# A change to a kernel

A Trainium2 kernel in Tile. Each change is traced through the code before it is run; then its result is given, and at the end why.

## The inputs

From the reference program:

~~~python
D_MODEL = 1024
BATCH = 1
SEQ = 2048
DEPTH = 1
DEC_BATCH = 8
DEC_SEQ = 16
PAST_LEN = 128
CHUNK = 64
GDN_HEADS = 4
GDN_HEAD_DIM = 128
GDN_WIDTH = GDN_HEADS * GDN_HEAD_DIM
SC_WIDTH = D_MODEL - GDN_WIDTH
GDN_CONV = 4
SC_CONV = 3
D_FF = -(-8 * D_MODEL // (3 * 256)) * 256
EPS = 1e-6
OFF_QKV = 3 * GDN_WIDTH
OFF_Z = OFF_QKV + GDN_WIDTH
OFF_B = OFF_Z + GDN_HEADS
OFF_A = OFF_B + GDN_HEADS
OFF_SB = OFF_A + SC_WIDTH
OFF_SC = OFF_SB + SC_WIDTH
IN_DIM = OFF_SC + SC_WIDTH
kernel_name = 'hybrid_gdn_shortconv_stream_step'
_drawn_inputs = setup_inputs
def setup_inputs(seed: int = 0) -> dict:
    key = jax.random.key(seed)
    ks = jax.random.split(key, 24)
    f32 = jnp.float32
    def nrm(k, shape, scale):
        return jax.random.normal(k, shape, f32) * scale
    def gain(k, shape):
        return 1.0 + 0.02 * jax.random.normal(k, shape, f32)
    dt = jnp.exp(jax.random.uniform(ks[9], (DEPTH, GDN_HEADS), f32, np.log(1e-3), np.log(1e-1)))
    return {
        'x_prompt': nrm(ks[0], (BATCH, SEQ, D_MODEL), 1.0),
        'x_sample': nrm(ks[1], (DEC_BATCH, DEC_SEQ, D_MODEL), 1.0),
        'cache_gdn_conv': nrm(ks[2], (DEPTH, DEC_BATCH, GDN_CONV - 1, 3 * GDN_WIDTH), 1.0),
        'state_gdn': nrm(ks[3], (DEPTH, DEC_BATCH, GDN_HEADS, GDN_HEAD_DIM, GDN_HEAD_DIM), 0.05),
        'cache_sc_conv': nrm(ks[4], (DEPTH, DEC_BATCH, SC_CONV - 1, SC_WIDTH), 1.0),
        'norm_mix_pre': gain(ks[5], (DEPTH, D_MODEL)),
        'w_in': nrm(ks[6], (DEPTH, D_MODEL, IN_DIM), D_MODEL ** -0.5),
        'conv_qkv_w': nrm(ks[7], (DEPTH, GDN_CONV, 3 * GDN_WIDTH), GDN_CONV ** -0.5),
        'a_log': jnp.log(jax.random.uniform(ks[8], (DEPTH, GDN_HEADS), f32, 1.0, 16.0)),
        'dt_bias': dt + jnp.log(-jnp.expm1(-dt)),
        'gdn_norm_w': gain(ks[10], (DEPTH, GDN_HEAD_DIM)),
        'conv_sc_w': nrm(ks[11], (DEPTH, SC_CONV, SC_WIDTH), SC_CONV ** -0.5),
        'w_o': nrm(ks[12], (DEPTH, D_MODEL, D_MODEL), D_MODEL ** -0.5),
        'norm_mix_post': gain(ks[13], (DEPTH, D_MODEL)),
        'norm_ffn_pre': gain(ks[14], (DEPTH, D_MODEL)),
        'w_gate': nrm(ks[15], (DEPTH, D_MODEL, D_FF), D_MODEL ** -0.5),
        'w_up': nrm(ks[16], (DEPTH, D_MODEL, D_FF), D_MODEL ** -0.5),
        'w_down': nrm(ks[17], (DEPTH, D_FF, D_MODEL), D_FF ** -0.5),
        'norm_ffn_post': gain(ks[18], (DEPTH, D_MODEL)),
    }
def setup_inputs(seed=0):
    import zlib
    import numpy as np
    out = dict(_drawn_inputs(seed))
    spreads = {}
    factors = {'gdn_norm_w': 5.744, 'norm_mix_post': 3.327, 'norm_ffn_pre': 3.429, 'norm_ffn_post': 5.037}
    for name, (base, spread) in spreads.items():
        noise = np.random.default_rng([zlib.crc32(name.encode()), seed]).standard_normal(out[name].shape)
        drawn = base * np.exp(spread * noise) if base else spread * noise
        out[name] = __import__('jax').numpy.asarray(drawn.astype(out[name].dtype))
    for name, factor in factors.items():
        out[name] = (out[name] * factor).astype(out[name].dtype)
    return out
~~~

## The kernel

This version passes the check below. Parts that the changes do not touch are left out, as marked.

~~~python
from contextlib import ExitStack
import numpy as np
import concourse.bass as bass
import concourse.tile as tile
from concourse import mybir
from concourse._compat import with_exitstack
F32 = mybir.dt.float32
F32R = mybir.dt.float32r
BF16 = mybir.dt.bfloat16
AF = mybir.ActivationFunctionType
ALU = mybir.AluOpType
PSUM = bass.MemoryType.PSUM
DRAM = bass.MemoryType.DRAM
P = 128
D = 1024
KD = D // P
H = 4
DFF = 2816
NF = DFF // P
NT = 17
SAMPLE = 16
NS = 8
LS = 16
EPS = 1e-6
NEG = -1.0e30
GROUPS = [[0, 1, 2, 3], [4, 5, 6, 7], [8, 9, 10], [11, 12, 16], [13, 14, 15]]
PLACE = {t: (gi, i) for gi, g in enumerate(GROUPS) for i, t in enumerate(g)}
MAXT = max(len(g) for g in GROUPS)
W1 = MAXT * P
WF = max(W1, 2 * P + NS * (LS + 3))
RAWG = -1
# ... lines 32 to 40 stand in the diff
TLS = True
O_SPLIT = 7
NPD, NPT, NPG = 3, 2, 2
NR, NKV, NACC = 3, 2, 3
XKB = 4
NHX = 2
NWB = 12
NDA = 6
NDR = 4
NWE = 4
NSP = 2
NDQ = 12
NDW = 21
FGROUPS = [list(range(0, 6)), list(range(6, 12)), list(range(12, 17))]
FPLACE = {t: (gi, i) for gi, g in enumerate(FGROUPS) for i, t in enumerate(g)}
FCHUNKS = [range(0, 4), range(4, 8), range(8, 12), range(12, 16), range(16, 22)]
FCH = {f: (ch, kk) for ch, c in enumerate(FCHUNKS) for kk, f in enumerate(c)}
# ... lines 58 to 60 left out
def shape_constants():
# ... lines 62 to 66 left out
    same = (i[:, None] // LS) == (i[None, :] // LS)
# ... lines 68 to 71 left out
    c[:, 640:648] = (i[:, None] // LS) == np.arange(NS)[None, :]
# ... lines 73 to 76 left out
def kernel_body(
    ctx: ExitStack,
# ... lines 79 to 99 left out
):
    nc = tc.nc
    V, A, G, T = nc.vector, nc.scalar, nc.gpsimd, nc.tensor
# ... lines 103 to 105 left out
    mixs = [dram.tile([P, 4, len(g) * P], F32, name=f"mixs{gi}") for gi, g in enumerate(GROUPS)]
    wsplit = [dram.tile([P, 2, KD, P], F32, name=f"wsplit{j}") for j in range(28)]
    hTd = [dram.tile([P, KD, len(g) * P], F32, name=f"hTd{gi}") for gi, g in enumerate(FGROUPS)]
    partd = [[dram.tile([len(g) // 2, P, 7, len(c) // 2, P], F32, name=f"partd{gi}_{ch}") for ch, c in enumerate(FCHUNKS)]
             for gi, g in enumerate(FGROUPS)]
    lastd = [dram.tile([P, 2, len(c) // 2, P], F32, name=f"lastd{ch}") for ch, c in enumerate(FCHUNKS)]
# ... lines 112 to 124 left out
    def rstd(small, ss, n, scale, eps, tag):
        m = small.tile([P, n], F32, tag=tag[0] + "m", name=tag + "m")
        V.tensor_scalar(out=m, in0=ss, scalar1=scale, scalar2=eps, op0=ALU.mult, op1=ALU.add)
        r = small.tile([P, n], F32, tag=tag + "r", name=tag + "r")
        G.tensor_tensor(out=r, in0=m, in1=neghalf[:, :n], op=ALU.pow)
        return r
    def mm3(ps, pairs):
        n = len(pairs)
        for i, (l, r) in enumerate(pairs):
            T.matmul(ps, l, r, start=(i == 0), stop=(i == n - 1))
    ps_o, ps_a = ExitStack(), ExitStack()
    ps_p = ctx.enter_context(ExitStack())
    with ExitStack() as ph:
# ... lines 138 to 141 left out
        small = ph.enter_context(tc.tile_pool(name="small", bufs=2))
# ... lines 143 to 158 left out
        mark = {}
        early_w, early_m, last_stores = [], [], []
        inner = ph.enter_context(ExitStack())
        psg = inner.enter_context(tc.tile_pool(name="psg", bufs=NPG, space=PSUM))
        pso = inner.enter_context(tc.tile_pool(name="pso", bufs=8 - NPD - NPT - NPG, space=PSUM))
        hp = inner.enter_context(tc.tile_pool(name="hp", bufs=KD + NHX))
        wp = inner.enter_context(tc.tile_pool(name="wp", bufs=2))
        cp = inner.enter_context(tc.tile_pool(name="cp", bufs=2))
        h4 = lambda a: a.rearrange("p (h d) -> p h d", h=H)
        sl = lambda a: a.rearrange("p (s l) -> p s l", s=NS)
        def bc(a):
            return a.unsqueeze(2).broadcast_to([P, H, P])
        def xbuf():
            return cp.tile([P, W1], F32, tag="xk", name="xk", bufs=XKB)
        def diagonal(r, n):
            rg = xbuf()
            V.tensor_mul(rg[:, :n * P].rearrange("p (t i) -> p t i", t=n), ident.unsqueeze(1).broadcast_to([P, n, P]),
                         r.unsqueeze(2).broadcast_to([P, n, P]))
            return rg
        def spread(rg, n):
            c = n * P
            ps = tbank()
            T.matmul(ps[:, :c], ones, rg[:, :c], start=True, stop=True)
            rb = small.tile([P, W1], F32, tag="rb", name="rb")
            A.copy(rb[:, :c], ps[:, :c])
            return rb
        def split(xk, k, c, hi, lo):
            h = hp.tile([P, W1], F32R, tag="hi", name="hi")
            l = hp.tile([P, W1], F32R, tag="lo", name="lo")
            mark["hi"] = A.activation(h[:, :c], xk[:, :c], AF.Copy, scale=g_pre[:, k:k + 1])
            V.scalar_tensor_tensor(l[:, :c], xk[:, :c], g_pre[:, k:k + 1],
                                   h[:, :c].bitcast(F32), op0=ALU.mult, op1=ALU.subtract)
            hi.append(h)
            lo.append(l)
        def x_rows_load(tiles, i, nx):
            if not i:
                nx["ss"] = small.tile([P, 2 * MAXT], F32, tag="xss", name="xss")
                nx["hi"], nx["lo"], nx["xk"] = [], [], []
            nx["xt"] = []
            for q in range(2):
                xt = cp.tile([P, W1], F32, tag="x", name="xt")
                with tc.issue_after(wloads[-1].ins):
                    nc.sync.dma_start(out=xt, in_=x[tiles[i], :, q * 512:(q + 1) * 512])
                nx["xt"].append(xt)
        def x_rows(i, nx):
            for q, xt in enumerate(nx["xt"]):
                acc = nx["ss"][:, q * MAXT + i:q * MAXT + i + 1]
                with tc.issue_after(mark["A"].ins):
                    A.activation(xt, xt, AF.Square, accum_out=acc)
        def x_factors(tiles, nx):
# ... lines 209 to 211 left out
            nx["rg"] = diagonal(rstd(small, ss[:, :n], n, 1.0 / D, EPS, "x"), n)
        def x_spread(tiles, nx):
            nx["rb"] = spread(nx["rg"], len(tiles))
        def x_load(tiles, k, nx):
            c, (gi, _) = len(tiles) * P, PLACE[tiles[0]]
            xk = xbuf() if k < KD - 2 else cp.tile([P, W1], F32, tag="x", name="xt")
            o = sum(len(g) for g in GROUPS[:gi]) * P
            with tc.issue_after(wloads[-1].ins):
                nc.sync.dma_start(out=xk[:, :c], in_=xT[k, :, o:o + c])
            nx["xk"].append(xk)
        def x_norm(tiles, k, nx):
            c, xk = len(tiles) * P, nx["xk"][k]
            with tc.issue_after(mark["V"].ins):
                V.tensor_mul(xk[:, :c], xk[:, :c], nx["rb"][:, :c])
        def x_split(tiles, k, nx):
            split(nx["xk"][k], k, len(tiles) * P, nx["hi"], nx["lo"])
        wloads = []
        stores = []
        def weights(j, gi):
            w2 = wp.tile([P, 2, KD, P], F32R, tag="w2", name="w2", bufs=3)
            wh, wl = w2[:, 0], w2[:, 1]
            late = j % 4 == 3
            if not (gi <= late or (gi == RAWG and j % 2)):
                wloads.append(nc.sync.dma_start(out=w2.bitcast(F32), in_=wsplit[j]))
                while stores:
                    stores.pop()()
                return wh, wl
            wr = wp.tile([P, KD, P], F32, tag="wr", name="wr", bufs=2)
            parts = 1 if wloads else 2
            for q in range(parts):
                c = slice(KD // parts * q, KD // parts * (q + 1))
                wload = nc.sync.dma_start(out=wr[:, c], in_=w_in[j, :, c])
                mark["cast"] = A.copy(wh[:, c], wr[:, c])
                mark["rest"] = V.tensor_tensor(out=wl[:, c], in0=wr[:, c], in1=wh[:, c].bitcast(F32), op=ALU.subtract)
            wloads.append(wload)
            while stores and len(wloads) > 3:
                stores.pop(0)()
# ... lines 249 to 255 stand in the diff
                j, gi = order.pop(0)
                pending.append((j, *weights(j, gi)))
        def matmuls(ps, w, hi, lo, c, ks):
            wh, wl = w
            for k in ks:
                for l, r in ((wh, hi), (wh, lo), (wl, hi)):
                    T.matmul(ps[:, :c], l[:, k, :], r[k][:, :c], start=(k == 0 and r is hi and l is wh), stop=(k == KD - 1 and l is wl))
        def taps(acc, raw, w, n):
            for d in range(n - 1):
                r = V.scalar_tensor_tensor(acc, raw(d), w[:, d:d + 1], acc, op0=ALU.mult, op1=ALU.add)
            return r
        def evacuate(out, src, rb, a, b):
            if rb is None:
# ... lines 269 to 274 stand in the diff
            n = len(tiles)
            npr = sum(t != SAMPLE for t in tiles)
            c, pc = n * P, npr * P
            w = cw[:, ci, :]
            acc = cp.tile([P, WF], F32, tag="acc", name="acc", bufs=NACC)
            R = cp.tile([P, 3 + WF], F32, tag="R", name="R", bufs=NR)
            f = pc
            G.tensor_copy(R[:, 0:3], hist[:, ci, :])
            evacuate(R[:, 3:3 + pc], ps[:, :pc], rb, 0, pc)
            G.tensor_copy(hist[:, ci, :], R[:, pc:pc + 3])
            if npr < n:
                f = pc + NS * (3 + LS)
                Rs = segments(R, pc, 3, 3 + LS)
                V.tensor_copy(Rs[:, :, 0:3], cch[:, ci])
# ... lines 289 to 301 stand in the diff
                T.transpose(ps[:, i * P:(i + 1) * P], src[:, i * P:(i + 1) * P], ident)
            return ps, ps[:, :n * P].rearrange("p (t d) -> p t d", d=P)
        def sumsq(ps, n, ss, h):
            sq = cp.tile([P, W1], F32, tag="cs", name="sq")
            A.activation(sq[:, :n * P], ps[:, :n * P], AF.Square)
            V.tensor_reduce(out=ss[:, :4 * n].rearrange("p (t h) -> p h t", h=H)[:, h], in_=sq[:, :n * P].rearrange("p (t d) -> p t d", d=P),
                            axis=AX.X, op=ALU.add)
        def sm(nm, w=4 * MAXT):
            return small.tile([P, w], F32, tag=nm, name=nm)
        def finish_block(j, ps, g):
            tiles, n, rb = g["tiles"], g["n"], g["rb"]
            c = n * P
            pc = g["npr"] * P
            kind, h = BLOCKS[j]
            if kind == "k":
                o = gp.tile([P, W1], F32, tag="kT", name="kT", bufs=H)
                conv_qkv(tiles, 4 + h, ps, o, rb)
                g["kT"].append(o)
                def later():
                    tb, t3 = turned(o, n)
                    sumsq(tb, n, g["ssk"], h)
                    A.copy(g["kt"][:, h, :n], t3)
                return later
            if kind == "q":
                o = gp.tile([P, W1], F32, tag="qT", name="qT", bufs=H)
                conv_qkv(tiles, h, ps, o, rb)
                g["qT"].append(o)
                def later():
                    tb, _ = turned(o, n)
                    sumsq(tb, n, g["ssq"], h)
                return later
            if kind == "v":
                raw = cp.tile([P, W1], F32, tag="vraw", name="vraw", bufs=NKV)
                conv_qkv(tiles, 8 + h, ps, raw, rb)
                def later():
                    _, t3 = turned(raw, n)
                    for i in range(n):
                        A.activation(g["vt"][:, h, i], t3[:, i], AF.Copy, scale=g["rt"][:, 4 * i + h:4 * i + h + 1])
                return later
            if kind == "z":
                src = ps[:, :c]
                if rb is not None:
# ... lines 344 to 355 stand in the diff
                cs = g["cs"]
                g["acc"] = acc = cp.tile([P, WF], F32, tag="acc", name="acc", bufs=NACC)
                u = cp.tile([P, 3 + WF], F32, tag="R", name="u", bufs=NR)
                f = pc
                G.tensor_copy(u[:, 0:2], shist[:, h, :])
                V.tensor_mul(u[:, 2:2 + pc], cs[:, :pc], ps[:, :pc])
                G.tensor_copy(shist[:, h, :], u[:, pc:pc + 2])
                if pc < c:
                    f = pc + NS * (2 + LS)
                    us = segments(u, pc, 2, 2 + LS)
                    V.tensor_copy(us[:, :, 0:2], sch[:, h])
                    V.tensor_mul(us[:, :, 2:], v(cs), v(ps))
                    V.tensor_copy(sch[:, h], us[:, :, LS:LS + 2])
                mark["A"] = A.activation(acc[:, :f], u[:, 2:2 + f], AF.Copy, scale=w[:, 2:3])
                mark["V"] = taps(acc[:, :f], lambda d: u[:, d:d + f], w, 3)
            if kind == "B":
                acc = g["acc"]
                last = h == 3 and g["gi"] + 1 == len(GROUPS)
                yo = wk.tile([P, W1], F32, tag="ye", name="yo") if last else cp.tile([P, W1], F32, tag="cs", name="yo")
                V.tensor_mul(yo[:, :pc], acc[:, :pc], ps[:, :pc])
                if pc < c:
                    V.tensor_mul(v(yo), segments(acc, pc, 0, 2 + LS)[:, :, 2:], v(ps))
                if rb is not None:
                    V.tensor_mul(yo[:, :c], yo[:, :c], rb[:, :c])
                if last:
                    last_stores.append((mixs[g["gi"]][:, h, :], yo[:, :c]))
                else:
                    nc.scalar.dma_start(out=mixs[g["gi"]][:, h, :], in_=yo[:, :c])
        def gate_matmuls(hi, lo, n, ks=range(KD), ps=None):
            ps = ps or bank()
            for k in ks:
                for v in (hi, lo):
                    T.matmul(ps[:16, :n * P], wba[:, k, :], v[k][:, :n * P], start=(k == 0 and v is hi), stop=(k == KD - 1 and v is lo))
            return ps
        def gate_products(g, ps=None):
            n, c = g["n"], g["n"] * P
            ps = ps or gate_matmuls(g["hi"], g["lo"], n)
            bsb = xbuf()[:16]
            src = ps[:16, :c]
            if g["rb"] is not None:
                src = bsb[:, :c]
                V.tensor_mul(src, ps[:16, :c], g["rb"][:16, :c])
            A.activation(bsb[:, :c], src, AF.Identity, scale=gsct[:, 0:1], bias=gbia[:, 0:1])
            g["bsb"] = bsb
        def gate_rates(g):
            n, bsb = g["n"], g["bsb"]
            ps = bank()
            for i in range(n):
                T.transpose(ps[:, i * 16:(i + 1) * 16], bsb[:, i * P:(i + 1) * P], ident[:16, :16])
# ... lines 405 to 413 left out
            A.activation(e[:, :m], ab[:, :m], AF.Exp, scale=-1.0)
# ... lines 415 to 426 left out
        def gate_sums(g):
# ... lines 428 to 430 left out
            q = 4 * g["npr"]
            T.matmul(ps[:, 0:q], tri_p, gg[:, 0:q], start=True, stop=True)
            T.matmul(ps[:, 64:64 + q], ones, gg[:, 0:q], start=True, stop=True)
            if g["npr"] < n:
                T.matmul(ps[:, q:q + 4], tri_s, gg[:, q:q + 4], start=True, stop=True)
                T.matmul(ps[:, 64 + q:64 + q + 4], blk_s, gg[:, q:q + 4], start=True, stop=True)
# ... lines 437 to 440 left out
                T.matmul(ps[:, 128:128 + 4 * NS], ones, gs, start=True, stop=True)
# ... lines 442 to 444 left out
            with tc.issue_after(A.activation(tl[:, :m], tl[:, :m], AF.Exp).ins):
                A.activation(eG[:, :m], ps[:, :m], AF.Exp)
                A.activation(eL[:, :m], ps[:, 64:64 + m], AF.Exp)
                if g["npr"] < n:
# ... lines 449 to 451 left out
                A.activation(sb[:, :m].rearrange("p (t h) -> p t h", h=H), g["sp3"][:, :n, 0:4], AF.Exp, scale=-1.0)
# ... lines 453 to 455 left out
        def gate_decay(g):
# ... lines 457 to 459 left out
            T.transpose(ps[:m, :P], nG[:, :m], ident)
            rw = small.tile([4 * MAXT, P], F32, tag="rw", name="rw", bufs=1)
            V.tensor_scalar_mul(rw[:m], ps[:m, :P], -1.0)
            grow = dram.tile([4 * MAXT, P], F32, name=f"grow{g['gi']}")
# ... lines 464 to 466 left out
        def decay_mask(g, i):
            dt, nG, t = g["dt"], g["nG"], g["tiles"][i]
            with tc.issue_after(mark["V"].ins):
# ... lines 470 to 477 left out
        def key_norms(g):
# ... lines 479 to 481 left out
            G.tensor_tensor(out=rt[:, :m], in0=ssk[:, :m], in1=half[:, :m], op=ALU.pow)
# ... lines 483 to 486 left out
        def pair_keys(g, i):
            c = slice(i * P, (i + 1) * P)
            ps = bank()
            for h in range(H):
                T.matmul(ps[:, h * P:(h + 1) * P], g["kT"][h][:, c], g["kT"][h][:, c], start=True, stop=True)
            V.tensor_mul(AU[:, i], h4(ps), g["dt"][:, i])
        def pair_queries(g, i):
            c = slice(i * P, (i + 1) * P)
            ps = bank()
            for h in range(H):
                T.matmul(ps[:, h * P:(h + 1) * P], g["kT"][h][:, c], g["qT"][h][:, c], start=True, stop=True)
            V.tensor_mul(g["dt"][:, i], h4(ps), g["dt"][:, i])
        def solve_load(g):
            n = g["n"]
            As, Ts = (wk.tile([P, NS * (P + LS)], F32, tag=nm, name=nm) for nm in ("As", "Ts"))
            Ts = Ts[:, :512]
            with tc.issue_after(wloads[-1].ins):
                nc.sync.dma_start(out=Ts, in_=half_eye)
            pk = wk.tile([P, H, P], F32, tag="kl", name="pk").rearrange("p h c -> p (h c)").rearrange("p (i x) -> p i x", i=32)
            if n < MAXT:
                G.memset(pk, 0.0)
            if g["npr"] < n:
                G.memset(U[:, g["npr"]], 0.0)
            for b in range(4):
                r = slice(32 * b, 32 * b + 32)
                A.copy(pk[r, :, :4 * n], AU[r, :n, :, r].rearrange("p t h i -> p i (t h)"))
# ... lines 513 to 524 left out
        def solve_store(g):
            utd = wk.tile([P, NS * (P + LS)], F32, tag="As", name="utd")
# ... lines 527 to 530 left out
        def level_a(g):
            n, npr, ud, td = g["n"], g["npr"], g["ud"], g["td"]
            ps = bank()
            for i in range(npr):
                for h in range(H):
                    q = (4 * i + h) * 32
                    for b in (0, 64):
                        r1, r2 = slice(b, b + 32), slice(b + 32, b + 64)
                        T.matmul(ps[r2, q:q + 32], AU[r1, i, h, r2], td[r1, i, h, :], start=True, stop=True)
            xs = wk.tile([P, NS * (P + LS)], F32, tag="Ts", name="xs")[:, :1024].rearrange("p (t h c) -> p t h c", t=MAXT, h=H)
            for b in (32, 96):
                ins = A.copy(xs[b:b + 32, :npr, :, 0:32], ps[b:b + 32, 0:128 * npr].rearrange("p (t h c) -> p t h c", t=npr, h=H))
            with tc.issue_after(ins.ins):
                for b in range(2):
                    r = slice(32 * b, 32 * b + 32)
                    A.copy(AU[r, :npr, :, r], td[r, :npr])
                for b in range(4):
                    r = slice(32 * b, 32 * b + 32)
                    (V.tensor_copy if g["gi"] else A.copy)(U[r, :n, :, r], ud[r, :n])
            g["xs"] = xs
        def level_b(g):
            npr, ud, xs = g["npr"], g["ud"], g["xs"]
            ps = bank()
            for i in range(npr):
                for h in range(H):
                    q = (4 * i + h) * 32
                    for b in (0, 64):
                        r1, r2 = slice(b, b + 32), slice(b + 32, b + 64)
                        T.matmul(ps[r2, q:q + 32], ud[r2, i, h, :], xs[r2, i, h, 0:32], start=True, stop=True)
                        T.matmul(ps[r1, q:q + 32], xs[r2, i, h, 0:32], ud[r2, i, h, :], start=True, stop=True)
            p4 = lambda r: ps[r, 0:128 * npr].rearrange("p (t h c) -> p t h c", t=npr, h=H)
            for b in (0, 64):
                r1, r2 = slice(b, b + 32), slice(b + 32, b + 64)
                V.tensor_scalar_mul(U[r1, :npr, :, r2], p4(r1), -1.0)
                if b == 0:
                    V.tensor_scalar_mul(AU[r2, :npr, :, r1], p4(r2), -1.0)
            G.memset(AU[0:32, :npr, :, 32:64], 0.0)
        LO, HI = slice(0, 64), slice(64, 128)
        def halves(npr):
            return [(a, min(2, npr - a)) for a in range(0, npr, 2)]
        def level_c(g):
            xs = wk.tile([P, NS * (P + LS)], F32, tag="Ts", name="xs")[:, :1024].rearrange("p (t h c) -> p t h c", t=MAXT, h=H)
            for a, m in halves(g["npr"]):
                ps = bank()
                for i in range(m):
                    for h in range(H):
                        q = (4 * i + h) * 64
                        T.matmul(ps[HI, q:q + 64], AU[LO, a + i, h, HI], AU[LO, a + i, h, LO], start=True, stop=True)
                A.copy(xs[HI, a:a + m], ps[HI, 0:256 * m].rearrange("p (t h c) -> p t h c", t=m, h=H))
            g["xs"] = xs
        def level_d(g):
            xs = g["xs"]
            for a, m in halves(g["npr"]):
                ps = bank()
                for i in range(m):
                    for h in range(H):
                        q = (4 * i + h) * 64
                        T.matmul(ps[LO, q:q + 64], xs[HI, a + i, h, :], U[HI, a + i, h, HI], start=True, stop=True)
                V.tensor_scalar_mul(U[LO, a:a + m, :, HI], ps[LO, 0:256 * m].rearrange("p (t h c) -> p t h c", t=m, h=H), -1.0)
        def out_norm(g, i, o):
# ... lines 591 to 597 left out
            for h in range(H):
                A.activation(o[:, h], o[:, h], AF.Copy, scale=f[:, h:h + 1])
        def out_turn(g, i, o):
            ps = tbank()
            for h in range(H):
                T.transpose(ps[:, h * P:(h + 1) * P], o[:, h, :], ident)
            ot = wk.tile([P, H, P], F32, tag="ot", name="ot")
            V.scalar_tensor_tensor(ot, h4(ps), g_hd, g["sz"][:, :, i * P:(i + 1) * P], op0=ALU.mult, op1=ALU.mult)
            if i + 1 < g["npr"] or g["gi"] + 1 < len(GROUPS):
                nc.scalar.dma_start(out=mixo[g["tiles"][i]], in_=ot)
            else:
                last_stores.append((mixo[g["tiles"][i]], ot))
        def tail_keys(g, i):
            kl = wk.tile([P, H, P], F32, tag="kl", name="kl")
            for h in range(H):
                A.activation(kl[:, h], g["kt"][:, h, i], AF.Copy, scale=g["tl"][:, 4 * i + h:4 * i + h + 1])
            return kl
        def chunk(g, i):
# ... lines 616 to 618 left out
            for h in range(H):
                T.matmul(ps[:, h * P:(h + 1) * P], g["kT"][h][:, c], S[:, h, :], start=True, stop=True)
# ... lines 621 to 626 left out
            for h in range(H):
                T.matmul(ps[:, h * P:(h + 1) * P], g["qT"][h][:, c], S[:, h, :], start=True, stop=True)
            o = wk.tile([P, H, P], F32, tag="o", name="o", bufs=2)
            for h in range(H):
                A.activation(o[:, h], ps[:, h * P:(h + 1) * P], AF.Copy, scale=g["eG"][:, 4 * i + h:4 * i + h + 1])
# ... lines 632 to 634 left out
            for h in range(H):
                T.matmul(ps[:, h * P:(h + 1) * P], U[:, i, h, :], r[:, h, :], start=True, stop=True)
            yt = wk.tile([P, H, P], F32, tag="yt", name="yt")
            A.copy(yt, h4(ps))
            yield
            ps = bank()
            for h in range(H):
                T.matmul(ps[:, h * P:(h + 1) * P], kl[:, h, :], yt[:, h, :], start=True, stop=True)
# ... lines 643 to 648 left out
            for h in range(H):
                T.matmul(ps[:, h * P:(h + 1) * P], g["dt"][:, i, h, :], yt[:, h, :], start=True, stop=True)
# ... lines 651 to 656 left out
        def sample_start(g, i):
            kz, qz = (wk.tile([P, NS * (P + LS)], F32, tag=tg, name=nm).rearrange("p (s x) -> p s x", s=NS)
                      for tg, nm in (("As", "kz"), ("Ts", "qz")))
            G.memset(kz, 0.0)
            G.memset(qz, 0.0)
            kl = AU[:, MAXT - 1]
            G.tensor_tensor(out=kl, in0=g["kt"][:, :, i, :], in1=bc(g["tl"][:, 4 * i:4 * i + 4]), op=ALU.mult)
# ... lines 664 to 666 left out
        def sample_head(g, i, h):
# ... lines 668 to 672 left out
            G.tensor_copy(kz[:, :, 0:LS], sl(g["kT"][h][:, c]))
            G.tensor_copy(qz[:, :, 0:LS], sl(g["qT"][h][:, c]))
            yield
            ps = bank()
            for z, q in ((kz, 0), (qz, P)):
                f = z.rearrange("p s x -> p (s x)")
                for s in range(NS):
                    T.matmul(ps[:, q:q + P], f[:, s * P:(s + 1) * P], st[:, s, :], start=(s == 0), stop=(s == NS - 1))
# ... lines 681 to 685 left out
            T.matmul(ps[:, :P], U[:, i, h, :], r[:, h, :], start=True, stop=True)
            A.copy(yt[h], ps[:, :P])
            yield
            ps = bank()
            T.matmul(ps[:, :P], g["dt"][:, i, h, :], yt[h], start=True, stop=True)
            V.tensor_add(o[:, h, :], o[:, h, :], ps[:, :P])
            for q, ye in enumerate(smp["ye"]):
                V.tensor_mul(ye, yt[h].unsqueeze(1).broadcast_to([P, 4, P]), bc(smask[:, 4 * q:4 * q + 4]))
            yield
            for q, ye in enumerate(smp["ye"]):
                ps = bank()
                T.matmul(ps, kl[:, h, :], ye.rearrange("p s v -> p (s v)"), start=True, stop=True)
                sq = st[:, 4 * q:4 * q + 4, :]
                V.tensor_mul(sq, sq, bc(g["eLs"][:, NS * h + 4 * q:NS * h + 4 * q + 4]))
                V.tensor_add(sq, sq, h4(ps))
            nc.scalar.dma_start(out=state_s[:, h].rearrange("s k v -> k s v"), in_=st)
            yield
        def new_group(gi, hi, lo, rb):
            tiles = GROUPS[gi]
            g = dict(gi=gi, tiles=tiles, n=len(tiles), npr=sum(t != SAMPLE for t in tiles), hi=hi, lo=lo, rb=rb,
# ... lines 706 to 709 left out
            return g
        def plan(g, nx, events):
            gi, n, npr = g["gi"], g["n"], g["npr"]
            def at(t, f, *a):
                events.setdefault(t, []).append(lambda: f(*a))
            def thread(ts, gen):
                for t in ts:
                    at(t, next, gen, None)
            if gi:
                at(2, gate_products, g)
            rates, sums, decay, mask, norms, pairs, load, store, levels, chunks = PLAN[gi]
            at(rates, gate_rates, g)
            at(sums, gate_sums, g)
            at(decay, gate_decay, g)
            at(norms, key_norms, g)
            for i in range(n):
                at(mask + i, decay_mask, g, i)
                at(pairs + 3 * (i // 2) + i % 2 - 1, decay_scale, g, i)
                at(pairs + 3 * (i // 2), pair_keys, g, i)
                at((33 if gi else 52) + 3 * (i // 2), pair_queries, g, i)
            at(load, solve_load, g)
            for b in range(4):
                at(load + 2 + 3 * b * (store - load - 2) // 13, solve, g, range(8 * b, min(31, 8 * b + 8)))
            at(store, solve_store, g)
            for t, f in zip(levels, (level_a, level_b, level_c, level_d)):
                at(t, f, g)
            t = chunks
            if npr < n:
                at(t, sample_start, g, npr)
                for h in range(H):
                    u = t + 1 + 7 * h
                    thread((u - (2 if h else 4), u, u + 3, u + 5, u + 7, u + 9), sample_head(g, npr, h))
                at(u + 10, lambda: out_norm(g, npr, smp["o"]))
# ... lines 743 to 749 stand in the diff
                for i in range(m):
                    at(43 + 4 * i, x_rows_load, tiles, i, nx)
                    at(46 + 4 * i, x_rows, i, nx)
                b = 47 + 4 * m + (0 if gi else 3)
                at(b - 3, x_factors, tiles, nx)
                at(b, x_spread, tiles, nx)
                ts = [62, 65, 68, 69, 70, 71, 72, 73]
                for k in range(KD):
                    at(ts[k], x_load, tiles, k, nx)
                    if k < NHX:
                        at(max(ts[k], b) + 3, x_norm, tiles, k, nx)
                        at(max(ts[k], b) + 4, x_split, tiles, k, nx)
                    else:
                        at(max(ts[k], b) + 4, x_norm, tiles, k, nx)
            else:
                at(64, ahead, g)
        def ahead(g):
            kt, vt, sz = (g[nm][:, :, MAXT - 1] if nm != "sz" else g[nm][:, :, W1 - P:] for nm in ("kt", "vt", "sz"))
            early_w[:] = [(U[:, MAXT - 1], AU[:, MAXT - 1]), (g["dt"][:, MAXT - 1], kt)]
            for k, halves in enumerate(early_w):
                for q, v in enumerate(halves):
                    nc.sync.dma_start(out=v, in_=w_o[k, :, 512 * q:512 * q + 512].rearrange("p (h c) -> p h c", h=H))
            early_m[:] = [vt, sz]
            nc.sync.dma_start(out=vt, in_=mixo[0])
            gi, i = PLACE[0]
            nc.sync.dma_start(out=sz, in_=mixs[gi][:, :, i * P:(i + 1) * P])
        def next_rows(gi, nx):
            tiles = GROUPS[gi]
            for k in range(NHX, KD):
                x_split(tiles, k, nx)
        region = ph.enter_context(ExitStack())
        region.enter_context(tc.manual_schedule(engines={mybir.EngineType.PE}))
        tiles = GROUPS[0]
        n = len(tiles)
# ... lines 784 to 789 stand in the diff
            nc.sync.dma_start(out=raw, in_=xs0[k])
            raws.append(raw)
            if not k:
                fetch()
            split(raw, k, c, hi, lo)
        fetch()
        for k, raw in enumerate(raws):
            if k % 2:
                sq = cp.tile([P, W1], F32, tag="cs" if k < 4 else "vraw", name="sq", bufs=2 if k < 4 else NKV)
            else:
                sq = xbuf()
                sqs.append(sq)
            with tc.issue_after(mark["cast"].ins), tc.issue_after(mark["rest"].ins):
                if k in (1, 3):
                    V.tensor_mul(sq[:, :c], raw, raw)
                else:
# ... lines 806 to 823 stand in the diff
        wba_r = vec[:, 77:141].rearrange("p (k c) -> p k c", c=8)
        gsct, gbia = vec[:16, 145:146], vec[:16, 146:147]
        cch = gp.tile([P, 12, NS, 3], F32, name="cch")
        sch = gp.tile([P, 4, NS, 2], F32, name="sch")
        hist = gp.tile([P, 12, 3], F32, name="hist")
        shist = gp.tile([P, 4, 2], F32, name="shist")
        G.memset(hist, 0.0)
        G.memset(shist, 0.0)
        nega = gp.tile([P, 4], F32, name="nega")
        wba = gp.tile([P, KD, 16], F32R, name="wba")
        with tc.issue_after(mark["hi"].ins):
            A.copy(wba[:, :, 0:8], wba_r)
            A.activation(nega, vec[:, 141:145], AF.Exp)
# ... lines 837 to 847 stand in the diff
                nc.sync.dma_start(out=masks, in_=consts[:, 256:904])
        events = {9: [constants]}
        def caches():
            with tc.issue_after(wloads[-1].ins):
                nc.sync.dma_start(out=cch, in_=cache_c)
                nc.sync.dma_start(out=sch, in_=cache_s)
        for gi, tiles in enumerate(GROUPS):
            if gi == 1:
                events.setdefault(30, []).append(caches)
            g = new_group(gi, hi, lo, rb)
            if gi == 0:
                g["rb2"] = rb2
# ... lines 860 to 866 stand in the diff
                ps = firsts[slot] if early else psd.tile([P, 512], F32, tag="d", name="dbank")
                for s, ks in enumerate((range(0, 3), range(3, 6), range(6, 8))):
                    if not early:
                        matmuls(ps, w, hi, lo, c, ks)
                    if s == 2:
# ... lines 872 to 882 stand in the diff
                next_rows(gi + 1, nx)
                hi, lo, rb = nx["hi"], nx["lo"], None
            events = {t - 3 * len(BLOCKS): f for t, f in events.items()}
            if SAMPLE in tiles:
                nc.scalar.dma_start(out=conv_s, in_=cch)
                nc.scalar.dma_start(out=sc_s, in_=sch)
        for t in sorted(events):
            for f in events[t]:
                f()
        region.close()
        nc.scalar.dma_start(out=state_p, in_=now["S"])
        nc.scalar.dma_start(out=conv_p, in_=hist)
        nc.scalar.dma_start(out=sc_p, in_=shist)
        inner.close()
        op = ps_o.enter_context(tc.tile_pool(name="op", bufs=1, reuse_waits="tile", side="right"))
        oa = ps_a.enter_context(tc.tile_pool(name="oa", bufs=1, reuse_waits="tile", side="right"))
# ... lines 899 to 901 left out
        spare = [op.tile([P, D], F32, tag="hx", name="hx"), op.tile([P, KD, P], F32, tag="ht", name="ht"),
                 oa.tile([P, KD, P], F32, tag="mr", name="mr")]
        wo = {k: [oa.tile([P, D], F32R, name=f"{nm}{k}") for nm in ("woh", "wol")] for k in reversed(range(KD))}
        woh, wol = ([wo[k][q] for k in range(KD)] for q in range(2))
        ready_m = []
        def mix_split(v):
            mh = oa.tile([P, KD // 2, P], F32R, tag="mh", name="mh", bufs=3)
            ml = oa.tile([P, KD // 2, P], F32R, tag="ml", name="ml", bufs=3)
            A.copy(mh, v)
            V.tensor_sub(ml, v, mh.bitcast(F32))
            return mh, ml
        for k in range(KD):
            wh, wl = wo[k]
            if k < len(early_w):
                for q, v in enumerate(early_w[k]):
                    a, b = (h4(w[:, 512 * q:512 * q + 512]) for w in (wh, wl))
                    A.copy(a, v)
                    V.tensor_sub(b, v, a.bitcast(F32))
            else:
                wr = op.tile([P, D], F32, tag="xo", name="wor", bufs=2)
                nc.sync.dma_start(out=wr, in_=w_o[k])
                A.copy(wh, wr)
                V.tensor_sub(wl, wr, wh.bitcast(F32))
            if k < 2:
                ready_m.append(mix_split(early_m[k]))
# ... lines 927 to 929 left out
        def o_load(t):
            mr = None
            if t:
                m = oa.tile([P, KD, P], F32, tag="mr", name="mr") if t > 1 else spare[2]
# ... lines 934 to 941 left out
        def o_tile(t):
            mr, xt = rows_in.pop(t)
# ... lines 944 to 947 left out
            for kh in range(2):
                mh, ml = halves_m[kh]
                for j in range(4):
                    k = 4 * kh + j
                    for ci, (m_, w_) in enumerate(((mh, woh), (mh, wol), (ml, woh))):
                        for n in range(2):
                            T.matmul(pss[n], m_[:, j, :], w_[k][:, n * 512:(n + 1) * 512],
                                     start=(k == 0 and ci == 0), stop=(k == KD - 1 and ci == 2))
# ... lines 956 to 963 left out
                omark["V"] = V.tensor_add(xt[:, c], xt[:, c], pss[n])
# ... lines 965 to 969 left out
        def o_rows(t, xt, ss):
# ... lines 971 to 976 left out
            ht = op.tile([P, KD, P], F32, tag="ht", name="ht") if t else spare[1]
            for n in range(2):
                ps = pft.tile([P, 512], F32, tag="t", name="ftbank")
                for q in range(4):
                    k = 4 * n + q
                    T.transpose(ps[:, q * P:(q + 1) * P], hx[:, k * P:(k + 1) * P], ident)
# ... lines 983 to 996 left out
    def down_chunk(ch):
        c = len(FCHUNKS[ch]) // 2
        def load(q):
            r = []
            for f in (FCHUNKS[ch][2 * q], FCHUNKS[ch][2 * q + 1]):
                t = dr.tile([P, D], F32, tag="dr", name="dr", bufs=4)
                with tc.issue_after(wl[0].ins) if not dring else ExitStack():
# ... lines 1004 to 1006 left out
        def part(i, q):
# ... lines 1008 to 1025 left out
            with tc.issue_after(cast[0].ins) if cast else ExitStack():
                A.copy(w[0], v)
            e = V if n % 3 == 2 else G
# ... lines 1029 to 1031 left out
        for lo in range(0, c, 2):
            qs = range(lo, min(lo + 2, c))
# ... lines 1034 to 1040 left out
    def prep_step(n):
        for _ in range(n):
            if dprep:
                try:
                    next(dprep[0])
                except StopIteration:
                    dprep.pop(0)
    dorder = range(len(FCHUNKS))
    late = ctx.enter_context(ExitStack())
    KH = KD // 2
    PARTS = ("B11", "T3", "T1", "T2", "B21", "T4", "B22")
    HW = max(len(g) for g in FGROUPS) * P // 2
    with ExitStack() as ph:
        ks = ctx.enter_context(tc.tile_pool(name="ks", bufs=1, reuse_waits="tile"))
        fp = ph.enter_context(tc.tile_pool(name="fp", bufs=1, reuse_waits="tile"))
        def ffn_load(gi, fs):
            hw = len(FGROUPS[gi]) * P // 2
            for k in range(KD):
                h = fs.tile([P, 2 * HW], F32, tag="h", name="fh", bufs=KD)
# ... lines 1060 to 1064 left out
        def ffn_sums(gi, hs, fs):
            hw = len(FGROUPS[gi]) * P // 2
            t3, t2 = [], []
            for k in range(KH):
                b11, b12, b21, b22 = blocks(gi, hs, k)
                t3.append(fs.tile([P, HW], F32, tag="t3", name="ft3", bufs=KH)[:, :hw])
                V.tensor_sub(t3[k], b22, b12)
                V.tensor_sub(b12, b12, b11)
                t2.append(fs.tile([P, HW], F32, tag="t2", name="ft2", bufs=KH)[:, :hw])
                V.tensor_sub(t2[k], b22, b12)
            return t3, t2
        def ffn_prep(gi, hs, sums=None, fs=None):
# ... lines 1077 to 1079 left out
            for nm in PARTS:
                for k in range(KH):
                    b11, b12, b21, b22 = blocks(gi, hs, k)
                    if nm == "T3" and not sums:
                        t3.append(fs.tile([P, HW], F32, tag="t3", name="ft3", bufs=KH)[:, :hw])
# ... lines 1085 to 1091 left out
                    v = t3[k] if nm == "T3" else {"B11": b11, "B21": b21, "B22": b22, "T1": b12}.get(nm, t2[k])
                    h = fp.tile([P, HW], F32R, tag=f"xh{nm}{k}", name="xh")
                    l = fp.tile([P, HW], F32R, tag=f"xl{nm}{k}", name="xl")
                    A.copy(h[:, :hw], v)
                    V.tensor_sub(l[:, :hw], v, h[:, :hw].bitcast(F32))
                    X[nm][0].append(h)
                    X[nm][1].append(l)
                yield X
        with tc.tile_pool(name="fs", bufs=1, reuse_waits="tile") as fs:
            hload = ffn_load(0, fs)
            hs = [next(hload) for _ in range(KH)]
# ... lines 1103 to 1105 left out
            for i in range(len(PARTS)):
                with tc.issue_after(omark["A"].ins), tc.issue_after(omark["V"].ins):
# ... lines 1108 to 1116 left out
        def gu_weights(gi, f):
            pool = fb if (gi * NF + f) % 2 else fe
            rg = pool.tile([P, D], F32, tag="rg", name="rg")
            ru = pool.tile([P, D], F32, tag="ru", name="ru")
            a11, a12, a21, a22 = rg[:, :512], rg[:, 512:], ru[:, :512], ru[:, 512:]
            e0 = V if gi else G
# ... lines 1123 to 1125 left out
            elif gi:
                nc.sync.dma_start(out=rg, in_=w_gu[f, 0].rearrange("p k c -> p (k c)"))
# ... lines 1128 to 1166 left out
        def gu_start(gi, f, X):
            hw = len(FGROUPS[gi]) * P // 2
            g_, f_, W, _ = fpend[0]
# ... lines 1170 to 1182 left out
        def gate_up(gi, f, X, banks):
            n = len(FGROUPS[gi])
            hw = n * P // 2
            g_, f_, W, _ = fpend.pop(0)
# ... lines 1187 to 1220 left out
            gmark["V"] = V.tensor_mul(v2, s7, c12)
# ... lines 1222 to 1236 left out
        for gi in range(len(FGROUPS)):
# ... lines 1238 to 1274 left out
    with ExitStack() as ph:
        da = ph.enter_context(tc.tile_pool(name="da", bufs=1, reuse_waits="tile"))
        dn = ph.enter_context(tc.tile_pool(name="dn", bufs=1, reuse_waits="tile"))
        MC = max(len(c) for c in FCHUNKS)
        def acc_add(dst, ps, eng=V):
# ... lines 1280 to 1295 left out
        def split(v, e, first=False):
            n = v.shape[-1]
            a = da.tile([P, 2, MC * P // 2], F32R, tag="as", name="as", bufs=NDA)
            ins = A.copy(a[:, 0, :n], v)
# ... lines 1300 to 1317 left out
        def finish(v, places, tail=False, hold=False):
# ... lines 1319 to 1326 left out
            for h in range(2):
                ins = V.tensor_mul(v[:, h], v[:, h], gpo[:, 512 * h:512 * h + 512])
            def rest(h, ins=None):
                c = slice(512 * h, 512 * h + 512)
                with tc.issue_after(ins.ins) if ins else ExitStack():
                    ins = V.scalar_tensor_tensor(xt[:, c], v[:, h], r, xt[:, c], op0=ALU.mult, op1=ALU.add)
# ... lines 1333 to 1338 left out
            for h in range(2):
                if tail:
                    held_rows[0](h, ins)
                ins = rest(h)
# ... lines 1343 to 1347 left out
        def down_pair(ch, u, last):
# ... lines 1349 to 1354 left out
            if u not in acc:
                acc[u] = dn.tile([P, 4, 512], F32, name=f"acc{gi}_{j}")
# ... lines 1357 to 1374 left out
        def down_single(ch, u):
            src = lastd[ch]
            a1, a2 = load_parts(src, 0, 2)
            if u not in acc:
                acc[u] = dn.tile([P, 2, 512], F32, name="accs")
# ... lines 1380 to 1396 left out
        acc, held_rows = {}, []
# ... lines 1398 to 1412 left out
def pack(i):
# ... lines 1414 to 1421 left out
    order = [("k", h) for h in range(4)] + [("v", h) for h in range(4)] + [("q", h) for h in range(4)]
# ... lines 1423 to 1448 left out
def kernel(**inputs):
# ... lines 1450 to 1453 left out
    for name, a in pack(inputs).items():
        arrays[f"in_{name}"] = a
        args.append(nc.dram_tensor(f"in_{name}", a.shape, mybir.dt.from_np(a.dtype), kind="ExternalInput").ap())
    for name, shape in _OUTS:
        args.append(nc.dram_tensor(f"out_{name}", shape, F32, kind="ExternalOutput").ap())
# ... lines 1459 to 1472 left out
~~~

## The check

Each version is built for the chip and then run in the instruction-level simulator with its race detector on. The run must end, and the outputs must be finite and agree with the reference within bounds. A version can fail by a data race, a semaphore race, a deadlock, NaN or inf, wrong values, a read of memory that it has not written, or a refusal by the build. The simulator fills memory that was never written with NaN and refuses most reads of bytes that still belong to an earlier tile. Tile gives a tile its slot at its first write; tiles of one tag take their slots in the order in which the code first writes them, while other ready work may be reordered; a deadlock over slots is found when the kernel is built.

## Change 1, to the kernel above

~~~diff
--- before.py
+++ after.py
@@ -32,9 +32,10 @@
 AX = mybir.AxisListType
 BLOCKS = [(kind, h) for kind in "kvqz" for h in range(H)] + [(kind, b) for b in range(4) for kind in "CHB"]
 SEQS = ([0, 12, 1, 13, 2, 14, 3, 15, 8, 16, 9, 17, 10, 4, 11, 5, 18, 6, 19, 7, *range(20, 28)],
+        [16, 17, 18, *range(0, 4), *range(8, 12), *range(12, 16), *range(4, 8), *range(19, 28)],
         [*range(0, 4), *range(8, 12), *range(12, 16), *range(4, 8), *range(16, 28)])
-PLAN = {0: (13, 19, 21, 25, 31, 32, 36, 49, (61, 63, 65, 67), 68),
-        1: (6, 12, 15, 19, 17, 24, 29, 42, (45, 48, 50, 52), 55),
+PLAN = {0: (13, 19, 21, 25, 31, 34, 38, 51, (63, 65, 67, 69), 71),
+        1: (15, 21, 24, 28, 26, 33, 38, 51, (55, 58, 60, 62), 65),
         2: (6, 12, 15, 21, 17, 27, 31, 47, (52, 55, 58, 60), 62),
         3: (6, 12, 15, 21, 17, 27, 31, 47, (53, 56, 59, 61), 63),
         4: (6, 12, 15, 21, 17, 27, 31, 47, (52, 55, 58, 60), 62)}
@@ -249,7 +250,7 @@
             if gi == late:
                 stores.append(lambda: nc.sync.dma_start(out=wsplit[j], in_=w2.bitcast(F32)))
             return wh, wl
-        order = [(j, gi) for gi in range(len(GROUPS)) for j in SEQS[gi > 0]]
+        order = [(j, gi) for gi in range(len(GROUPS)) for j in SEQS[min(gi, 2)]]
         pending = []
         def fetch():
             if order:
@@ -269,6 +270,11 @@
                 A.copy(out, src)
             else:
                 V.tensor_mul(out, src, rb[:, a:b] if len(out.shape) == 2 else sl(rb[:, a:b]))
+        held_silu = []
+        def flush(ins=None):
+            with tc.issue_after(ins.ins) if ins and held_silu else ExitStack():
+                while held_silu:
+                    held_silu.pop(0)()
         def segments(flat, pc, o, n):
             return flat[:, pc + o:pc + o + NS * n].rearrange("p (s x) -> p s x", s=NS)
         def conv_qkv(tiles, ci, ps, dst, rb):
@@ -289,13 +295,18 @@
                 evacuate(Rs[:, :, 3:], sl(ps[:, pc:c]), rb, pc, c)
                 V.tensor_copy(cch[:, ci], Rs[:, :, LS:LS + 3])
             if rb is None and npr == n:
-                A.activation(acc[:, :f], ps[:, :f], AF.Copy, scale=w[:, 3:4])
+                ins = A.activation(acc[:, :f], ps[:, :f], AF.Copy, scale=w[:, 3:4])
             else:
-                A.activation(acc[:, :f], R[:, 3:3 + f], AF.Copy, scale=w[:, 3:4])
+                ins = A.activation(acc[:, :f], R[:, 3:3 + f], AF.Copy, scale=w[:, 3:4])
+            flush(ins)
             mark["V"] = taps(acc[:, :f], lambda d: R[:, d:d + f], w, 4)
-            mark["A"] = A.activation(dst[:, :pc], acc[:, :pc], AF.Silu)
-            if npr < n:
-                A.activation(sl(dst[:, pc:c]), segments(acc, pc, 0, 3 + LS)[:, :, 3:], AF.Silu)
+            def silu():
+                mark["A"] = A.activation(dst[:, :pc], acc[:, :pc], AF.Silu)
+                if npr < n:
+                    A.activation(sl(dst[:, pc:c]), segments(acc, pc, 0, 3 + LS)[:, :, 3:], AF.Silu)
+            held_silu.append(silu)
+            if rb is not None:
+                flush()
         def turned(src, n):
             ps = tbank()
             for i in range(n):
@@ -344,12 +355,13 @@
                     src = g["sz"][:, h, :c]
                     V.tensor_mul(src, ps[:, :c], rb[:, :c])
                 mark["A"] = A.activation(g["sz"][:, h, :c], src, AF.Silu)
+                flush(mark["A"])
             w = scw[:, h, :]
             v = lambda a: sl(a[:, pc:c])
             if kind == "C":
                 g["cs"] = cs = cp.tile([P, W1], F32, tag="cs", name="cs")
                 if rb is None:
-                    A.copy(cs[:, :c], ps[:, :c])
+                    flush(A.copy(cs[:, :c], ps[:, :c]))
                 else:
                     V.tensor_mul(cs[:, :c], ps[:, :c], g["rb2"][:, :c])
             if kind == "H":
@@ -743,7 +755,7 @@
                 at(u + 15, lambda: out_turn(g, npr, smp["o"]))
             for i in range(npr):
                 thread((t, t + 2, t + 4, t + 10), chunk(g, i))
-                t = min(t + 6, 3 * len(BLOCKS) + 1)
+                t += 6
             if nx is not None:
                 tiles = GROUPS[gi + 1]
                 m = len(tiles)
@@ -784,6 +796,10 @@
         c = n * P
         hi, lo, sqs = [], [], []
         firsts = [psd.tile([P, 512], F32, tag="d", name="dbank") for _ in range(NPD)]
+        idle = xbuf().bitcast(F32R)
+        G.memset(idle.bitcast(F32), 0.0)
+        for _ in range(10):
+            T.matmul(firsts[0], idle[:, :P], idle, start=True, stop=True)
         raws = []
         for k in range(KD):
             raw = (U if k < 4 else AU)[:, k % 4].rearrange("p h c -> p (h c)")[:, :c]
@@ -806,18 +822,25 @@
                     A.activation(sq[:, :c], raw, AF.Square)
                 if k % 2:
                     squared = V.tensor_add(sqs[-1][:, :c], sqs[-1][:, :c], sq[:, :c])
+                if k in (3, 7):
+                    sq = sqs.pop()
+                    squared = V.tensor_add(sqs[-1][:, :c], sqs[-1][:, :c], sq[:, :c])
+                if k == 7:
+                    sq = sqs.pop()
+                    squared = V.tensor_add(sqs[-1][:, :c], sqs[-1][:, :c], sq[:, :c])
         for k in range(KD):
             matmuls(firsts[0], pending[0][1:], hi, lo, c, [k])
         fetch()
         matmuls(firsts[1], pending[1][1:], hi, lo, c, range(KD))
-        matmuls(firsts[2], pending[2][1:], hi, lo, c, range(5))
         psn = tbank()
         for k, sq in enumerate(sqs):
             for i in range(n):
                 T.matmul(psn[:, 2 * i:2 * i + 1], sq[:, i * P:(i + 1) * P], ones[:, 0:1], start=(k == 0 and i == 0),
-                         stop=(k == 3 and i == n - 1), skip_group_check=True)
+                         stop=(i == n - 1), skip_group_check=True)
         rx = rstd(small, psn[:, :2 * n].rearrange("p (t c) -> p t c", c=2)[:, :, 0], n, 1.0 / D, EPS, "x")
         rg = diagonal(rx, n)
+        matmuls(firsts[2], pending[2][1:], hi, lo, c, range(5))
+        rb = spread(rg, n)
         matmuls(firsts[2], pending[2][1:], hi, lo, c, range(5, KD))
         cw = vec[:, 17:65].rearrange("p (c d) -> p c d", d=4)
         scw = vec[:, 65:77].rearrange("p (c d) -> p c d", d=3)
@@ -837,11 +860,8 @@
         with tc.issue_after(squared.ins):
             V.tensor_sub(wba[:, :, 8:16], wba_r, wba[:, :, 0:8].bitcast(F32))
             V.tensor_scalar_mul(nega, nega, -1.0)
-        gps = gate_matmuls(hi, lo, n, range(0, 4))
-        rb = spread(rg, n)
-        gate_matmuls(hi, lo, n, range(4, KD), gps)
+        gps = gate_matmuls(hi, lo, n)
         rb2 = small.tile([P, W1], F32, tag="rb2", name="rb2", bufs=1)
-        V.tensor_mul(rb2[:, :c], rb[:, :c], rb[:, :c])
         G.memset(U, 0.0)
         def constants():
             with tc.issue_after(wloads[-1].ins):
@@ -860,7 +880,7 @@
             nx = {} if gi + 1 < len(GROUPS) else None
             plan(g, nx, events)
             c = len(tiles) * P
-            for slot, j in enumerate(SEQS[gi > 0]):
+            for slot, j in enumerate(SEQS[min(gi, 2)]):
                 jj, *w = pending.pop(0)
                 assert jj == j
                 early = gi == 0 and slot < NPD
@@ -872,11 +892,12 @@
                         later = finish_block(j, ps, g)
                         if later:
                             kind = BLOCKS[j][0]
-                            wait = (7 if kind == "v" else 13) if not gi else 13 - n if kind == "q" else 10 - n
+                            wait = (7 if kind == "v" else 13) if not gi else {"q": 13 - n, "k": 8, "v": 7}.get(kind)
                             events.setdefault(3 * slot + wait, []).insert(0, later)
                         fetch()
                         if gi == 0 and slot == 0:
                             gate_products(g, gps)
+                            V.tensor_mul(rb2[:, :c], rb[:, :c], rb[:, :c])
                     for f in events.pop(3 * slot + s, ()):
                         f()
             if nx is not None:
~~~

### Trace

Step 1. The hunks in the diff's order.
- SEQS gains a middle order for group 1. PLAN rows 0 and 1 change.
- `order` and the slot loop index SEQS with `min(gi, 2)`.
- `held_silu` and `flush` are added in front of `conv_qkv`.
- `conv_qkv` wraps its Silu writes of `dst` (tags kT, qT, vraw) in a closure, and runs it at once only if `rb is not None`.
- `finish_block`: the z activation flushes, and C's copy flushes when `rb is None`.
- `plan`: chunk spacing becomes `t += 6` without a cap.
- Start: an `idle` tile of tag xk, a memset, and ten matmuls into `firsts[0]`.
- Squares: two further adds reduce `sqs` to one tile, and the `stop` flag changes.
- `firsts[2]`'s matmuls and `spread` move; the gate matmuls become one call; `rb2`'s multiply moves into slot 0.
- `wait` becomes `{"q": 13 - n, "k": 8, "v": 7}` for gi > 0.

Step 2. Is the new sequence a permutation? It has 3 + 4 + 4 + 4 + 4 + 9 = 28 entries, from 16, 17, 18, then 0..3, 8..11, 12..15, 4..7, then 19..27. Each block appears once. Blocks 16, 17, 18 are C0, H0, B0, in the order that `g["cs"]` and `g["acc"]` need. The fetch order and the slot loop use the same index, so `assert jj == j` holds.

Slots in group 1: C0 H0 B0 at 0 to 2, k at 3 to 6, q at 7 to 10, z at 11 to 14, v at 15 to 18, the rest at 19 to 27.

Step 3. The ten warm-up matmuls. `idle` is [128, 512] F32R, zeroed through its F32 view by GpSimd in SBUF, which is legal. The output is one bank of 512 fp32. Each has start=True, and the real group on `firsts[0]` begins with `start=(k == 0 and r is hi and l is wh)`, which per the Trainium skill's PSUM page clears the bits and overwrites. Nothing reads the zeros. Tile orders the memset before the matmuls.

Step 4. The squares. Even k appends, odd k adds. After k=1: [s0]; k=2: [s0, s2]; k=3: s2 takes sq3, is popped and added to s0. After k=5: [s0, s4]; k=6: [s0, s4, s6]; k=7: s6 takes sq7, is popped into s4, then s4 is popped into s0. One tile is left, holding the whole sum. The matmul loop then has k=0 only; start falls on i=0, and each column is written once. The result is right.

The tag xk has four buffers: idle, s0, s2, s4 take them; s6 needs one back, and idle or s2 is free by then. `rg` reuses a released one. No cycle shows there.

Step 5. `spread`, `rb2` and the gate. `psn` and `spread` each take a tbank out of NPT = 2. `rb` exists before `new_group`. `rb2` is first read by a C block of group 0, at slot 8 (block 16 is SEQS[0][9], so slot 9); it is written in slot 0. That closes.

Step 6. The flush chain. For gi > 0, `rb` is None, so each Silu stays in `held_silu` until the next slot's `finish_block`, at s == 2. A block in slot s therefore has its `dst` written in the trace at 3s + 5, not at 3s + 2. Is there always a flusher in the next slot? After k, q or v comes another conv block, z0 (block 12), or a C block: 19 after v3 in group 1, 16 after v3 in groups 2 to 4. `flush` sits on all three paths. Nothing is lost.

Step 7. Do the `later` closures come after the flush? k: 3s + 8, v: 3s + 7, q: 3s + 9 or 3s + 10, all above 3s + 5. For k3 of group 1, s = 6: 26, which equals `norms` = 26; the closure is inserted at index 0, so it runs before `key_norms`. For groups 2 to 4, k3 is at 9 + 8 = 17 = `norms`, likewise. v3 of group 1 ends at 61, before chunks at 65.

Step 8. The other readers of kT and qT in group 1. `pair_keys` is at `pairs + 3 * (i // 2)`, with pairs = 33. k3 has s = 6, so its Silu is traced at 23. That one is safe.

`pair_queries` is at a different place, in a line that the diff leaves alone:
`at((33 if gi else 52) + 3 * (i // 2), pair_queries, g, i)`
For group 1 this gives 33 for i = 0, 1 and 36 for i = 2, 3. It reads `g["qT"][h][:, c]` for h = 0..3.

Which q tiles are written by 33? q0 in slot 7 is flushed in slot 8 at 26; q1 at 29; q2 in slot 9 at 32. q3 is in slot 10: its `finish_block` runs at 3 * 10 + 2 = 32. There `flush(ins)` issues q2's Silu, then q3's own is appended to `held_silu`; with `rb` None the closing `flush()` is not taken. `g["qT"].append(o)` puts the tile in the list all the same, so there is no index error.

The next `flush` is in slot 11, block 12 (z0), at s == 2, hence t = 35. Could anything flush between 32 and 33? The flush sites are conv blocks, z and C; slot 11 at s = 0 only issues matmuls over `range(0, 3)` and then pops events[33]. Nothing does.

Step 9. Following that to its end. At t = 33 `pair_queries(g, 0)` issues a matmul with `g["qT"][3]` as the moving operand, and `pair_queries(g, 1)` does the same. The tile comes from `gp.tile(..., tag="qT", bufs=H)` and has had no write: its only writer is the held Silu, traced two steps later. Tile derives dependencies from the traced order, so the matmul has no write to wait for, and the later Silu is ordered after the read instead. PE runs under `manual_schedule`, so the matmul is not moved past its place either. The tile takes its slot only at the first write, and all four qT slots were used by group 0's tiles, so the bytes are another tile's, or unassigned.

For i = 2, 3 at 36 the Silu of 35 has been traced, so only the first two tiles are affected.

Step 10. Is it group 1 alone? In groups 2 to 4 the q blocks are in slots 4 to 7, q3 is flushed at 26, and 33 is later. Group 0 flushes at once. In the former code q3 of group 1 was in slot 7 and was written at 23. The fault comes from the shift to slot 10 together with the held Silu.

Step 11. Chunk spacing. Group 0 starts at 71, 77, 83, 89, with the last step at 99; group 1 at 65 to 83, the last at 93. Times past 83 are moved to the next group by `t - 3 * len(BLOCKS)`, 99 becoming 15, ahead of group 1's mask at 28. `now`'s use and parts of `chunk` are left out, so slot reuse there is not fully settled.

Step 12. Weighing. The start-up hunks, the sum of squares and the sequence check out. The read of q3's tile at t = 33 in group 1 is certain on every schedule, as it lies in the traced order itself. The likely report is a read of a tile not yet written, or of bytes that belong to an earlier tile; NaN or a builder complaint over an unplaced tile are weaker alternatives.

Verdict before the run: it reads memory that it has not written, or goes out of bounds (chance of passing: 4 in 100).

### Result

The version read memory that it had not written, or went out of bounds.

~~~text
RuntimeError: Attempt to read data for sbuf tensor qT_2822 (id: 378) accessed memory that's potentially conflicting with
  - qT_1149 (line 337, id: 166)
~~~

## Trying a fix

Step 9 found it: qT_2822 (id 378) is group 1's unwritten q3 tile, read at t = 33, while qT_1149 (id 166, the entry with line 337) is an earlier qT tile still owning those bytes. The held Silu comes at 35, so pair_queries must start later.

~~~diff
--- before.py
+++ after.py
@@ -739,5 +739,5 @@
                 at(pairs + 3 * (i // 2) + i % 2 - 1, decay_scale, g, i)
                 at(pairs + 3 * (i // 2), pair_keys, g, i)
-                at((33 if gi else 52) + 3 * (i // 2), pair_queries, g, i)
+                at({0: 52, 1: 36}.get(gi, 33) + 3 * (i // 2), pair_queries, g, i)
             at(load, solve_load, g)
             for b in range(4):
~~~

Group 1's queries move to 36 and 39, after q3's Silu at 35 and after pair_keys at 33 and 36, which need dt before it is overwritten. The chunks start at 65, so dt is ready. solve_load at 38 now precedes the second pair, but it takes AU, not dt. No tile is added. Groups 0, 2, 3 and 4 keep their times. The remaining risk is a second fault in the new chunk spacing or in left-out lines. Chance of passing: 85 in 100.

The patched version passed the check.

The pass bears out that group 1's query products had to wait for the held Silu: starts at 36 and 39 lie behind 35. The patch cures the fault and keeps the deferred Silus and the new slot order; it gives up the early start of those products. That `solve_load` does not take `dt` rests partly on left-out lines. Flushing q3's Silu in its own slot would be another place to mend. The patched version was not run on a chip.

## Why change 1 failed

The rule comes from the section "The check": most reads of bytes that still belong to an earlier tile are refused, and a tile gets its slot at its first write. In the kernel before change 1, q3 of group 1 was in slot 7 and its Silu was issued at once, at 23, ahead of the reads. The result on a chip would be wrong too, since nothing makes the matmul wait for the Silu and it multiplies other data.

The trace in hindsight. Step 8 decided it, and its numbers hold, as do step 10's 23 and 26. One false phrase: step 5 says `rb2` is first read "at slot 8"; block 16 is `SEQS[0][9]`, slot 9, as its own bracket says. Written in slot 0, it is safe either way. Step 11's open doubt about chunk spacing is settled, for this check, by the patched version, which has the same `t += 6`; it also keeps the warm-up matmuls and the square sums.

To carry over. When a change moves blocks to later slots, defers their last write, or does both, recompute the write time of each such block and compare it with every consumer scheduled at a fixed time, including those in lines the diff leaves alone.
